# A change to a kernel

A Trainium2 kernel in Tile. Each change is traced through the code before it is run; then its result is given, and at the end why.

## The inputs

From the reference program:

~~~python
D_MODEL = 1024
BATCH = 1
SEQ = 1024
DEPTH = 2
RNN_WIDTH = 1024
RNN_BLOCKS = 16
RNN_CONV = 4
LRU_C = 8.0
NSA_HEADS = 16
NSA_KV_HEADS = 4
HEAD_DIM = 64
GQA_REP = NSA_HEADS // NSA_KV_HEADS
CMP_BLOCK = 32
CMP_STRIDE = 16
CMP_HIDDEN = 128
SLC_BLOCK = 64
SLC_TOPK = 4
WINDOW = 256
Q_CHUNK = 64
FORCE_BONUS = 1.0e4
ROPE_THETA = 500000.0
ROPE_DIM = HEAD_DIM // 4
SC_WIDTH = D_MODEL
SC_CONV = 3
D_FF = 2816
FFN_CONV = 3
EPS = 1e-6
NEG = -1e30
AB_SPLITS = (RNN_WIDTH, RNN_WIDTH, NSA_HEADS * HEAD_DIM) + (NSA_KV_HEADS * HEAD_DIM,) * 6 + (3 * NSA_HEADS,)
AB_IN = sum(AB_SPLITS)
AB_MIX = RNN_WIDTH + NSA_HEADS * HEAD_DIM
kernel_name = 'hybrid_rglru_nsa_shortconv_trunk'
~~~

The reference program's inputs, by name, type and shape:

~~~text
x: float32 [1, 1024, 1024]
c: float32 [1, 1024]
mod_w: float32 [2, 1024, 6144]
mod_b: float32 [2, 6144]
norm_mix_pre: float32 [2, 1024]
norm_mix_post: float32 [2, 1024]
norm_ffn_pre: float32 [2, 1024]
norm_ffn_post: float32 [2, 1024]
ab_w_in: float32 [1, 1024, 4656]
ab_conv_w: float32 [1, 4, 1024]
ab_conv_b: float32 [1, 1024]
lru_w_r: float32 [1, 16, 64, 64]
lru_b_r: float32 [1, 1024]
lru_w_i: float32 [1, 16, 64, 64]
lru_b_i: float32 [1, 1024]
lru_lam: float32 [1, 1024]
cmp_pe_k: float32 [1, 32, 64]
cmp_pe_v: float32 [1, 32, 64]
cmp_wk1: float32 [1, 2048, 128]
cmp_wk2: float32 [1, 128, 64]
cmp_wv1: float32 [1, 2048, 128]
cmp_wv2: float32 [1, 128, 64]
ab_w_out: float32 [1, 2048, 1024]
sc_w_in: float32 [1, 1024, 3072]
sc_conv_w: float32 [1, 3, 1024]
sc_conv_b: float32 [1, 1024]
sc_w_out: float32 [1, 1024, 1024]
ffn_w_gate: float32 [2, 1024, 2816]
ffn_w_up: float32 [2, 1024, 2816]
ffn_conv_w: float32 [2, 3, 2816]
ffn_conv_b: float32 [2, 2816]
ffn_w_down: float32 [2, 2816, 1024]
~~~

## The kernel

This version passes the check below. Parts that the changes do not touch are left out, as marked.

~~~python
import math
from contextlib import ExitStack
import itertools
import numpy as np
import concourse.bass as bass
import concourse.tile as tile
from concourse import mybir
from concourse._compat import with_exitstack
FT = mybir.dt.float32
FR = mybir.dt.float32r
BF = mybir.dt.bfloat16
AF = mybir.ActivationFunctionType
OP = mybir.AluOpType
# ... lines 14 to 17 left out
D = 1024
# ... lines 19 to 22 left out
FF = 2816
NF = FF // 128
# ... lines 25 to 28 left out
EPS = 1e-6
# ... lines 30 to 44 left out
def _unit_order():
# ... lines 46 to 48 left out
    for k in range(8):
        order += [("modk", k, h) for h in range(2)]
        order += [("ab", j) for j, after in zip((24, 25, 36), (1, 2, 3)) if after == k]
    later = mod(0, 2, 4, 3)
    ab = [("ab", 28), ("ab", 29), ("k1", 0), ("k1", 1)]
    ab += [("ab", j) for j in (26, 27, 32)] + [("v1", 0), ("v1", 1)]
    ab += [("ab", j) for j in (33, 16, 17, 18, 19, 20, 21, 22, 23, 34, 35)]
    ab += [("ab", 0), ("ab", 8)]
    for j in range(7):
        ab += [("ab", j + 1), ("lru", j), ("ab", 9 + j)]
    ab += [("lru", 7), ("ab", 30), ("ab", 31)]
    for n, u in enumerate(ab):
        order.append(u)
        if u[0] == "ab" and later and n > 0:
            order.append(later.pop(0))
# ... lines 64 to 66 left out
    def out(kind, n):
        for th in range(2):
            order.extend(kind + (dh, fp) for dh in range(2) for fp in range(n // 2))
    def ffn(i, mods):
        for f in range(NF):
            order.extend([("fg", i, f), ("fu", i, f)])
            for _ in range(2 if f % 8 == 7 else 1):
                if mods and f > 0:
                    order.append(mods.pop(0))
        order.extend(mods)
        out(("fd", i), NF)
    ffn(0, mod(0, 5) + mod(1, 1, 0))
    mods = mod(1, 2, 4, 3)
    for c in range(4):
        for us in ((8 + 2 * c, 16 + 2 * c), (9 + 2 * c, 17 + 2 * c), (2 * c, 2 * c + 1)):
            order.extend(("sc", u) for u in us)
            if c > 0 or us[0] > 8:
                order.extend(mods.pop(0) for _ in range(2))
# ... lines 85 to 89 left out
UNIT_AT = {u: i for i, u in enumerate(dict.fromkeys(UNITS))}
GATES = ("ab", 36)
# ... lines 92 to 96 left out
class K:
# ... lines 98 to 102 left out
    def pool(self, name, bufs=1, **kw):
        return self.tc.tile_pool(name=name, bufs=bufs, reuse_waits="tile", **kw)
# ... lines 105 to 107 left out
    def pool_sub(self, out, a, b):
        self.nc.gpsimd.tensor_tensor(out, a, b, op=OP.subtract)
# ... lines 110 to 127 left out
    def w_pump(self, ahead):
        upto = min(len(UNITS), self.w_next + ahead)
        while True:
            moved = False
            while self.w_dma_n < len(UNITS) and self.w_room():
# ... lines 133 to 142 left out
            while self.w_split_n < upto and self.w_split_n < self.w_dma_n:
# ... lines 144 to 153 left out
                st = self.w_st.pop(i)
                if UNITS[i] == GATES:
                    h3, s3 = (x.rearrange("p (k n) -> p k n", n=128) for x in (hi, st))
                    self.nc.scalar.copy(h3[:, :, :64], s3[:, :, :64])
                    self.pool_sub(h3[:, :, 64:], s3[:, :, :64], h3[:, :, :64].bitcast(FT))
# ... lines 159 to 163 left out
                self.nc.scalar.copy(hi, st)
                for c in (slice(0, 512), slice(512, 1024)):
                    self.pool_sub(lo[:, c], st[:, c], hi[:, c].bitcast(FT))
# ... lines 167 to 182 left out
    def w_free(self, i, pump=0):
        if _is_raw(UNITS[i]):
            self.w_done.add(i)
            self.w_st.pop(i)
        else:
            self.w_hl.pop(i)
# ... lines 189 to 191 left out
    def mod_unit(self, i, v, k):
# ... lines 193 to 200 left out
        if k == 7:
            macc = self.macc
            def columns():
                m = self.psbig().rearrange("p a (b n) -> p (a b) n", n=128)
# ... lines 205 to 209 left out
            self.mod_due.append(columns)
    def mods_here(self, limit=99):
        n = 0
        while n < limit and self.w_next < len(UNITS) and _is_mod(UNITS[self.w_next]):
            self.mod_unit(*UNITS[self.w_next][1:])
            n += 1
            if n % 8 == 5 and self.mod_due:
                self.mod_due.pop()()
        if self.mod_due:
            self.mod_due.pop()()
    def mod_col(self, gain, i, v):
        c = self.p_sm.tile([128, 8], FT, name="rowc", bufs=2)
        self.nc.vector.scalar_tensor_tensor(c, self.modc[:, i, v * 8:v * 8 + 8], 1.0, self.col(gain, 0, 8), op0=OP.add, op1=OP.mult)
        return c
    def row(self, out, gain, i, v):
        nc = self.nc
        c = self.mod_col(gain, i, v)
        for h in range(2):
            ps = self.ps1()
            for k in range(4):
                nc.tensor.transpose(ps[:, k * 128:(k + 1) * 128], c[:, 4 * h + k:4 * h + k + 1].to_broadcast([128, 128]), self.ident)
            nc.scalar.copy(out[:, h * 512:(h + 1) * 512], ps)
    def rstd(self, x, junk):
        nc = self.nc
        v = self.p_sm.tile([128, 1], FT, name="rs_v", bufs=8)
        nc.scalar.activation(junk, x, AF.Square, accum_out=v)
        nc.vector.tensor_scalar(v, v, 1.0 / D, EPS, op0=OP.mult, op1=OP.add)
        r = self.p_sm.tile([128, 1], FT, name="rs_r", bufs=8)
        nc.gpsimd.tensor_tensor(r, v, self.mhalf, op=OP.pow)
        return r
    def bnd1(self, tt, rowG, src, dst, x, last=False):
        nc = self.nc
        s = slice(tt * 128, (tt + 1) * 128)
        nc.sync.dma_start(x, src[s, :])
        y = self.y[tt]
        r = self.rstd(y, self.junk())
        nc.vector.tensor_tensor(y, y, rowG, op=OP.mult)
        nc.vector.scalar_tensor_tensor(x, y, r, x, op0=OP.mult, op1=OP.add)
        nc.sync.dma_start(dst[s, :], x)
        if not last:
            r = self.rstd(x, self.junk())
            nc.scalar.activation(y, x, AF.Copy, scale=r)
    def proj(self, w, ps, m=128, halves=(0, 1)):
        hi, lo = w
# ... lines 254 to 260 left out
    def split(self, hi, lo, x, eng="pool", act=True):
        if act:
            self.nc.scalar.copy(hi, x)
        else:
            self.nc.vector.tensor_copy(hi, x)
        if eng == "pool":
            self.pool_sub(lo, x, hi.bitcast(FT))
        else:
            self.nc.vector.tensor_tensor(lo, x, hi.bitcast(FT), op=OP.subtract)
    def y_tile(self, n, name="y"):
        return self.p_y.tile([128, 1024], FT, name=name, tag=f"y{n}")
    def run(self):
        nc, tc, ctx, aps = self.nc, self.tc, self.ctx, self.aps
        self.p_c = ctx.enter_context(tc.tile_pool(name="const", bufs=1))
        self.p_sm = ctx.enter_context(tc.tile_pool(name="small", bufs=2))
# ... lines 276 to 283 left out
        self.mhalf = self.p_c.tile([128, 1], FT, name="mhalf")
        nc.vector.memset(self.mhalf, -0.5)
# ... lines 286 to 288 left out
        self.d_x = [self.p_d.tile([T, D], FT, name=f"d_x{i}") for i in range(3)]
# ... lines 290 to 294 left out
        self.d_act = [self.p_d.tile([n, 128, T], FT, name=f"d_act{i}") for i, n in enumerate((NF, 8, NF))]
# ... lines 296 to 309 left out
    def mixer_ab_in(self, es, es_kv):
# ... lines 311 to 317 left out
        self.psbig = lambda: p_ps.tile([128, 2, 512], FT, name="mm")
        self.ps1 = lambda: p_ps.tile([128, 2, 512], FT, name="mm")[:, 0, :]
# ... lines 320 to 325 left out
        with self.pool("wkA0") as p:
            xs = []
            xt = p.tile([128, 8, T], FT, name="xt")
            self.new_macc = lambda v: self.p_sm.tile([128, D], FT, name="macc", bufs=1)
            self.p_w0, self.n0 = p, 2
            for tt in range(NT):
                xs.append(p.tile([128, D], FT, name="xs", bufs=8))
# ... lines 333 to 339 left out
            xps = [self.psbig() for _ in range(3)]
            mps = self.psbig()
# ... lines 342 to 344 left out
            opened, ks, mas, wait = {}, [], {}, []
            def x_tile(tt):
                x = xs[tt]
                r = self.rstd(x, h_lo[:, tt, :])
# ... lines 349 to 355 left out
                nc.scalar.copy(xt[:, :, tt * 128:(tt + 1) * 128], psf)
            def mod_k(k, h, ui, w):
# ... lines 358 to 379 left out
                wait.append(k)
            def h_k(k):
                sc, sh = A[:, k:k + 1], self.modc[:, 0, k:k + 1]
                hf = p.tile([128, D], FT, name="xs", bufs=8)
                nc.scalar.activation(h_hi[:, k, :], xt[:, k, :], AF.Identity, scale=sc, bias=sh)
                nc.scalar.activation(hf, xt[:, k, :], AF.Identity, scale=sc, bias=sh)
                for s in (slice(0, 512), slice(512, 1024)):
                    self.pool_sub(h_lo[:, k, s], hf[:, s], h_hi[:, k, s].bitcast(FT))
                ks.append(k)
                for want in opened:
                    part(want, k)
            def part(want, k):
# ... lines 392 to 396 left out
                for n, (st, mv, m) in enumerate(parts):
# ... lines 398 to 400 left out
            def next_unit():
# ... lines 402 to 405 left out
                else:
                    opened[u] = (ui, w, self.psbig())
                    for k in ks:
# ... lines 409 to 411 left out
            while UNITS[self.w_next][0] == "modk" or len(opened) < 3:
                while len(wait) > 1:
                    h_k(wait.pop(0))
                next_unit()
            while wait:
                h_k(wait.pop(0))
# ... lines 418 to 421 left out
        nc.scalar.activation(spt[:, 1], spt[:, 0], AF.Exp, scale=-1.0)
# ... lines 423 to 445 left out
        def later(n, f):
            due.append((self.tick + n, next(seq), f))
# ... lines 448 to 454 left out
        def unit(want, m=128):
            ui, w = self.w_get(want)
            ps = self.psbig()
# ... lines 458 to 460 left out
        def step():
# ... lines 462 to 480 left out
        def kc_unit(b, t):
            if t == 0:
                kcs[b] = []
                for e in range(2):
                    x = kcp.tile([128, NG, KCW], FR, name=f"kc{e}")
                    nc.vector.tensor_copy(x[:, :, T - 1:], z[:, None, :KCW - T + 1].to_broadcast([128, NG, KCW - T + 1]))
                    kcs[b].append(x)
            hi, lo = kcs[b]
            if b == 0:
                ui, _, ps = opened[("ab", 24 + t)]
                self.w_free(ui)
            else:
                ps = unit(("ab", 26 + t))
            for s in range(2):
                for o in range(2):
                    src = flat(ps)[64 * s:64 * s + 64, o:]
                    r = slice(64 * o, 64 * o + 64)
                    g = 2 * t + s
                    nc.scalar.copy(hi[r, g, :T - o], src)
                    nc.vector.tensor_tensor(lo[r, g, :T - o], src, hi[r, g, :T - o].bitcast(FT), op=OP.subtract)
            step()
        def compress(b):
            kc = kcs[b]
            us = [self.w_get(("k1" if b == 0 else "v1", i)) for i in range(2)]
            ps = self.psbig()
# ... lines 506 to 528 left out
            def second():
                ps = self.psbig()
                if b == 0:
                    hi, lo = w2["wk2"]
                    o = ps[:, 0, :256]
                    for n, (st, m) in enumerate(((hi, gh), (hi, gl_), (lo, gh))):
                        nc.tensor.matmul(o, st, m, start=(n == 0), stop=(n == 2))
                    o = o.rearrange("p (g n) -> p g n", g=NG)
                    for s in range(2):
                        r = slice(64 * s, 64 * s + 64)
                        nc.scalar.copy(bdk[0][r, :, r], o[r])
                        nc.vector.tensor_tensor(bdk[1][r, :, r], o[r], bdk[0][r, :, r].bitcast(FT), op=OP.subtract)
                else:
                    hi, lo = w2["wv2"]
                    for g in range(NG):
                        sl = slice(g * 64, g * 64 + 64)
                        for n, (st, m) in enumerate(((gh, hi), (gh, lo), (gl_, hi))):
                            nc.tensor.matmul(ps[:64, 0, sl], st[:, sl], m, start=(n == 0), stop=(n == 2))
                    o = ps[:64, 0, :256].rearrange("p (g n) -> p g n", g=NG)
                    for r in (slice(0, 64), slice(64, 128)):
                        nc.scalar.copy(vcmp[r, :, 0], o)
                        nc.vector.tensor_tensor(vcmp[r, :, 1], o, vcmp[r, :, 0].bitcast(FT), op=OP.subtract)
            return second
        def k_unit(b, t):
            ps = unit(("ab", (28 if b == 0 else 32) + t))
            hi, lo = big("t1", FR), big("t2", FR)
            nc.scalar.copy(hi, flat(ps))
            nc.vector.tensor_tensor(lo, flat(ps), hi.bitcast(FT), op=OP.subtract)
            for e, x in enumerate((hi, lo)):
                for s in range(2):
                    nc.sync.dma_start(self.d_k[b, 2 * t + s, e], x[64 * s:64 * s + 64].bitcast(FT))
            step()
# ... lines 561 to 563 left out
        ui, _, ps = opened[GATES]
        self.w_free(ui)
        gl, g2 = big("t4"), big("t6")
        nc.scalar.copy(g2[:64], flat(ps)[64:])
        nc.vector.tensor_tensor(gl[:64], flat(ps)[:64], g2[:64], op=OP.add)
        nc.scalar.activation(gl[:64], gl[:64], AF.Sigmoid)
        def gates_t():
            ps = self.psbig()
            for tt in range(NT):
                nc.tensor.transpose(ps[:, 0, tt * 64:(tt + 1) * 64], gl[:64, tt * 128:(tt + 1) * 128], self.ident[:64, :64])
            nc.scalar.copy(gates, ps[:, 0, :].rearrange("p (t c) -> p t c", c=64)[:, :, :48])
        later(3, gates_t)
        step()
# ... lines 577 to 591 left out
        def rope(rows, n):
            xs = []
            for x in range(2):
                a = rp.tile([128, T], FT, name=f"ra{x}")
                b = rp.tile([128, T], FT, name="ru")
                nc.sync.dma_start(a[:n], rows(x, 0))
                nc.sync.dma_start(b[:n], rows(x, 1))
                self.pool_add(a[:n], a[:n], b[:n])
                xs.append(a)
            c, s = cs[:n, 0], cs[:n, 1]
            for x in range(2):
# ... lines 603 to 606 left out
                nc.vector.tensor_tensor(t[:n], t[:n], u[:n], op=OP.subtract if x == 0 else OP.add)
# ... lines 608 to 610 left out
                nc.sync.dma_start(rows(x, 0), hi[:n].bitcast(FT))
                nc.sync.dma_start(rows(x, 1), lo[:n].bitcast(FT))
# ... lines 613 to 616 left out
        def q_cmp(j, qh, ql):
            g = j // 2
            ps = self.psbig()
# ... lines 620 to 625 left out
            nc.scalar.copy(sT, flat(ps))
            def trans():
                ps = self.psbig()
# ... lines 629 to 639 left out
                nc.vector.tensor_tensor(s3, s3, mx[:, :, None].to_broadcast([128, 16, NCMP]), op=OP.subtract)
# ... lines 641 to 656 left out
                dst = self.d_pg[g, :, :, 2 * (j % 2):2 * (j % 2) + 2, :].rearrange("t p s n -> p t (s n)")
                nc.sync.dma_start(dst, pg.rearrange("p (t n) -> p t n", t=NT))
# ... lines 659 to 685 left out
        for j in range(8):
            ps = unit(("ab", 16 + j))
            hi, lo = big("t1", FR), big("t2", FR)
            nc.scalar.activation(hi, flat(ps), AF.Copy, scale=0.125)
            nc.vector.scalar_tensor_tensor(lo, flat(ps), 0.125, hi.bitcast(FT), op0=OP.mult, op1=OP.subtract)
            for b, x in enumerate((hi, lo)):
# ... lines 692 to 694 left out
            step()
        def flush():
            while due:
# ... lines 698 to 700 left out
        def v_unit(b, t, vt, mk_vx):
            ps = unit(("ab", (30 if b == 0 else 34) + t))
            nc.scalar.copy(vt, flat(ps))
            def v_t():
                ps = self.psbig()
# ... lines 706 to 708 left out
                src = psf.rearrange("p t (g d) -> p g t d", g=2)
                for gg in range(2):
                    vx = mk_vx().rearrange("p (t e d) -> p t e d", t=NT, e=2)
                    nc.scalar.copy(vx[:, :, 0, :], src[:, gg])
                    nc.vector.tensor_tensor(vx[:, :, 1, :], src[:, gg], vx[:, :, 0, :].bitcast(FT), op=OP.subtract)
                    nc.sync.dma_start(self.d_v[b, 2 * t + gg], vx.rearrange("p t e d -> p (t e d)").bitcast(FT))
            later(2-b, v_t)
            step()
# ... lines 717 to 725 left out
        def conv(j):
            ps = unit(("ab", j))
# ... lines 728 to 730 left out
            nc.scalar.activation(xc, X, AF.Identity, scale=cw(3), bias=self.col("ab_cb", j))
# ... lines 732 to 735 left out
            step()
            return xc, xh, xl
        def gate(j):
            ps = unit(("ab", 8 + j))
            gg = big("t4")
            nc.scalar.activation(gg, flat(ps), AF.Gelu_apprx_tanh)
            step()
            return gg
        def rnn(j, xc, xh, xl, gg):
# ... lines 745 to 749 left out
            for e, bias in enumerate(("b_r", "b_i")):
                ps = self.psbig()
                w = slice(128 * e, 128 * e + 128)
                for n, (st, mv) in enumerate(((bh, xh), (bh, xl), (bl, xh))):
# ... lines 754 to 757 left out
                gt.append(t)
            r, i = gt
            th = big("t7")
            nc.scalar.activation(th, r, AF.Tanh, scale=sp8[:, 1, j:j + 1])
            a = r
            nc.scalar.activation(a, r, AF.Exp, scale=sp8[:, 0, j:j + 1])
            w = big("t8")
            nc.scalar.activation(w, a, AF.Square)
# ... lines 766 to 775 left out
        nxt = conv(0), gate(0)
        for j in range(7):
            (x, gg), x1 = nxt, conv(j + 1)
            rnn(j, *x, gg)
            nxt = x1, gate(j + 1)
        rnn(7, *nxt[0], nxt[1])
# ... lines 782 to 793 left out
    def load_k(self, g):
        ks = []
        for b in range(2):
# ... lines 797 to 799 left out
            ks.append(t.bitcast(FR))
        self.KV[g] = [ks, None]
    def load_v(self, g):
        vs = []
        for b in range(2):
            t = self.p_kv.tile([128, NT, 2, HD], FT, name=f"v{b}", bufs=1)
            self.nc.sync.dma_start(t.rearrange("p t e d -> p (t e d)"), self.d_v[b, g])
            vs.append(t.bitcast(FR))
# ... lines 808 to 816 left out
    def attention(self, es):
# ... lines 818 to 824 left out
        self.junk = lambda: p2.tile([128, D], BF, name="junk")
        mk_pb = lambda: p2.tile([128, 1024], FT, name="pb", bufs=4)
# ... lines 827 to 829 left out
        for f in (mk_pb, self.junk, mk_ol, mk_of, mk_oc):
            f()
        p2.tile([128, 512], FT, name="dummy", bufs=1)
        self.ps1 = lambda: p_dn.tile([128, 512], FT, name="dn")
# ... lines 834 to 837 left out
        def y_half(tt, h, ps):
# ... lines 839 to 841 left out
            else:
                nc.scalar.copy(y, ps)
                self.y_has.add((tt, h))
        def down_half(tt, h, ws, ah, al, s):
            ps = p_dn.tile([128, 512], FT, name="dn")
            n, last = 0, 3 * len(ws) - 1
            for f, (hi, lo) in enumerate(ws):
# ... lines 849 to 858 left out
        def filler(c, ws):
            tts = [qt for _, qt in self.order[8 * c:8 * c + 8]]
            rn_load(c, tts[0])
            for n, tt in enumerate(tts):
                if n < 7:
                    rn_load(c, tts[n + 1])
                t = rn.pop((c, tt))
                for h in range(2):
                    yield lambda h=h, t=t, tt=tt: down_half(tt, h, ws, t[:, :, 0, :], t[:, :, 1, :], slice(0, 128))
        def score_steps(st):
# ... lines 869 to 874 left out
            ks = KV[g][0]
# ... lines 876 to 878 left out
            for hp in range(2):
                mx = p.tile([128, 2, 4], FT, name="mx", bufs=3)
                sm = p.tile([128, 2, 2], FT, name="sm", bufs=3)
                for hh in range(2):
                    h = 2 * hp + hh
                    P = mk_pb() if qt >= 4 else p.tile([128, 512], FT, name="ps", bufs=4)
                    W = p.tile([128, 384], FT, name="pw", bufs=8)
                    st["P"].append(P)
                    st["W"].append(W)
                    def scores(h=h, hh=hh, P=P, W=W, mx=mx, sm=sm):
                        prev = -3e38
                        for c0 in range(0, nk, 512):
                            n = min(512, nk - c0)
                            ps = p_s.tile([128, 512], FT, name="s")
                            for e in range(2):
                                nc.tensor.matmul(ps[:, :n], q[:, h, :], ks[0][:, e, c0:c0 + n], start=(e == 0), stop=(e == 1))
                            acc = mx[:, hh, c0 // 512:c0 // 512 + 1]
                            nc.vector.tensor_tensor_reduce(out=P[:, c0:c0 + n], in0=ps[:, :n], in1=bt[:, c0:c0 + n], scale=1.0,
                                                           scalar=prev, op0=OP.add, op1=OP.max, accum_out=acc)
                            prev = acc
                        ps = p_s.tile([128, 512], FT, name="s")
                        for e in range(2):
                            nc.tensor.matmul(ps[:, :nw], q[:, h, :], ks[1][:, e, w0:nk], start=(e == 0), stop=(e == 1))
                        accw = mx[:, hh, 2:3]
                        nc.vector.tensor_tensor_reduce(out=W[:, :nw], in0=ps[:, :nw], in1=win[:, 384 - nw:], scale=1.0,
                                                       scalar=-3e38, op0=OP.add, op1=OP.max, accum_out=accw)
# ... lines 905 to 907 left out
                        nc.scalar.activation(P[:, :nk], P[:, :nk], AF.Exp, bias=mx[:, hh, li:li + 1], accum_out=sm[:, hh, 0:1])
                        nc.scalar.activation(W[:, :nw], W[:, :nw], AF.Exp, bias=accw, accum_out=sm[:, hh, 1:2])
                    yield scores
                def norm(hp=hp, sm=sm):
                    nc.vector.reciprocal(sm, sm)
                    nc.vector.tensor_tensor(sm, sm, gates[:, qt, 4 * g + 2 * hp:4 * g + 2 * hp + 2, 1:3], op=OP.mult)
                    for hh in range(2):
                        P, W = st["P"][2 * hp + hh], st["W"][2 * hp + hh]
# ... lines 916 to 918 left out
        def pv_steps(st):
# ... lines 920 to 923 left out
            tiles = {}
            O = p_o.tile([128, 4, 128], FT, name="o")
            last = len(items) - 1
            def tr(n):
# ... lines 928 to 930 left out
                for h in range(4):
                    if kind == "c":
                        src = pg[:, h, :]
                    elif kind == "s":
                        src = st["P"][h][:, k * 128:(k + 1) * 128]
                    else:
                        src = st["W"][h][:, k * 128 - w0:k * 128 - w0 + 128]
                    nc.tensor.transpose(ps[:m, h, :], src, self.ident)
                hi = p2.tile([128, 4, 128], FR, name="pth", bufs=3)
                nc.scalar.copy(hi[:m], ps[:m])
                if kind == "c":
                    nc.vector.tensor_tensor(hi[m:], ps[:m], hi[:m].bitcast(FT), op=OP.subtract)
                    tiles[n] = (hi, None)
                else:
                    lo = p2.tile([128, 4, 128], FR, name="ptl", bufs=3)
                    nc.vector.tensor_tensor(lo, ps, hi.bitcast(FT), op=OP.subtract)
                    tiles[n] = (hi, lo)
            def pv(n):
                kind, k = items[n]
                hi, lo = tiles.pop(n)
# ... lines 951 to 954 left out
                if lo is not None:
# ... lines 956 to 965 left out
            nc.scalar.copy(ol, O[64:])
# ... lines 967 to 970 left out
            nc.scalar.copy(oc[:, 0], of)
            nc.vector.tensor_tensor(oc[:, 1], of, oc[:, 0].bitcast(FT), op=OP.subtract)
# ... lines 973 to 983 left out
        for _ in score_steps_run(score_steps(cur)):
            pass
        for n, (g, qt) in enumerate(units):
# ... lines 987 to 991 left out
            nxt = None
            sc = iter(())
            if n + 1 < len(units):
                if units[n + 1][0] != g:
                    load_k(g + 1)
                nxt = unit_load(*units[n + 1])
                sc = score_steps(nxt)
# ... lines 999 to 1005 left out
            for _ in pvs:
                k += 1
                while done_s < ns and done_s * npv <= k * ns:
# ... lines 1009 to 1012 left out
                while done_f < nf and (done_f + 1) * npv <= (k + 1) * nf:
# ... lines 1014 to 1021 left out
            for h in range(2):
                down_half(qt, h, ws, oc[:, 0], oc[:, 1], slice(0, 128))
            if g == NG - 1:
                if n % 8 == 0:
                    rowG = self.p_sm.tile([128, D], FT, name="macc", bufs=1)
                    self.row(rowG, "mix_post0", 0, 2)
                    bx = self.p_kv.tile([128, 2, T], FT, name="k0", bufs=2)
                if nxt:
                    self.bnd1(qt, rowG, aps["x"], self.d_x[0], bx[:, n % 2, :])
                else:
                    self.last = (qt, rowG)
            cur = nxt
        for x in wsr[NG - 1] + wsa[NG - 1]:
            self.w_free(x[0])
    def rest(self, es):
# ... lines 1037 to 1041 left out
        self.psbig = lambda: p_ps.tile([128, 2, 512], FT, name="mm")
        self.ps1 = lambda: p_ps.tile([128, 512], FT, name="one", bufs=6)
        self.junk = lambda: p_j.tile([128, D], BF, name="junk")
        half = lambda h: slice(512 * h, 512 * h + 512)
# ... lines 1046 to 1048 left out
        def wsplit(src):
            hi, lo = p_x.tile([128, 512], FR, name="xh", bufs=10), p_x.tile([128, 512], FR, name="xl", bufs=10)
            nc.scalar.copy(hi, src)
            self.pool_sub(lo, src, hi.bitcast(FT))
            return hi, lo
        def pair_jobs(u1, u2, plain):
            self.mods_here()
            i1, s1 = self.w_get(u1)
            a11, a12 = s1[:, half(0)], s1[:, half(1)]
# ... lines 1058 to 1061 left out
            a21, a22 = s2[:, half(0)], s2[:, half(1)]
# ... lines 1063 to 1073 left out
            S1, S2, S3, S4 = S12[:, half(0)], S12[:, half(1)], S34[:, half(0)], S34[:, half(1)]
# ... lines 1075 to 1078 left out
            tt(S2, S1, a11, op=OP.subtract)
            yield
            wt[u1, "S2"] = wsplit(S2)
            tt(S3, a11, a21, op=OP.subtract)
            yield
            wt[u1, "S1"] = wsplit(S1)
            tt(S4, a12, S2, op=OP.subtract)
# ... lines 1086 to 1094 left out
        def out_jobs(u, th):
            self.mods_here()
            i, s = self.w_get(u)
            fp = u[-1]
            wt[u, 2 * fp] = wsplit(s[:, half(0)])
            yield
            wt[u, 2 * fp + 1] = wsplit(s[:, half(1)])
            self.w_free(i, 2)
            yield
        def phases():
            fg = lambda i: [(("fg", i, f), ("fu", i, f)) for f in range(NF)]
            sc = [p for c in range(4) for p in ((8 + 2 * c, 16 + 2 * c), (9 + 2 * c, 17 + 2 * c), (2 * c, 2 * c + 1))]
            out = lambda kind, n: [kind + (dh, fp) for _ in range(2) for dh in range(2) for fp in range(n // 2)]
            return [fg(0), out(("fd", 0), NF), [(("sc", a), ("sc", b)) for a, b in sc], out(("sco",), 8), fg(1), out(("fd", 1), NF)]
        def all_jobs():
            for n, us in enumerate(phases()):
                for m, u in enumerate(us):
                    for _ in (out_jobs(u, 0) if n % 2 else pair_jobs(*u, m < 2)):
# ... lines 1113 to 1115 left out
        def jobs_upto(n):
            while done[0] < n and next(jobs, None) is not None:
                done[0] += 1
        def job_count(n):
            return sum(2 * len(us) if m % 2 else 7 * len(us) - 6 for m, us in enumerate(phases()[:n]))
        BLK = {"B11": (0, 1), "B21": (2, 3), "B22": (4, 5), "T1": (6, 7), "T2": (8, 9), "T3": (11, 12), "T4": (13, 10)}
        hb = {}
        def new_blocks(names):
            for b in names:
                hb[b] = [slot(n, b).rearrange("p a (b n) -> p (a b) n", n=512) for n in BLK[b]]
        def temp(n, name):
            return slot(n, name, FT).rearrange("p a (b n) -> p (a b) n", n=512)
        def bsplit(b, k, x, dve=False):
            hi, lo = hb[b][0][:, k, :], hb[b][1][:, k, :]
            nc.scalar.copy(hi, x)
            if dve:
                nc.vector.tensor_tensor(lo, x, hi.bitcast(FT), op=OP.subtract)
            else:
                self.pool_sub(lo, x, hi.bitcast(FT))
        def trans(ps, th, k):
            for q in range(4):
                nc.tensor.transpose(ps[:, q * 128:(q + 1) * 128], self.y[4 * th + q][:, k * 128:(k + 1) * 128], self.ident)
        def affine(out, ps, AB, k):
            nc.vector.tensor_scalar(out, ps, AB[0][:, k:k + 1], AB[1][:, k:k + 1], op0=OP.mult, op1=OP.add)
        h1 = []
        def keep_first():
            h1[:] = [temp(12, "h11"), temp(13, "h21")]
        def h_first(th, AB, keep, ks=range(8)):
            for k in ks:
                if k % 4 == 0:
                    new_blocks(("B11", "B21")[k // 4:k // 4 + 1])
                    if keep and k == 0:
                        keep_first()
                ps = self.ps1()
                trans(ps, th, k)
                hf = h1[k // 4][:, k % 4, :] if keep else p_x.tile([128, 512], FT, name="hf", tag="xl" if k % 2 else "xh", bufs=10)
                affine(hf, ps, AB, k)
                bsplit(("B11", "B21")[k // 4], k % 4, hf, k % 2 == 0)
        def h_again(k):
            if k == 0:
                keep_first()
            hi, lo = (x[:, k % 4, :].bitcast(FT) for x in hb[("B11", "B21")[k // 4]])
            nc.vector.tensor_tensor(h1[k // 4][:, k % 4, :], hi, lo, op=OP.add)
        class Second:
            def __init__(s, th, AB):
                s.th, s.AB = th, AB
                new_blocks(("B22", "T1"))
                s.x12, s.x22, s.t1, s.b21, s.t4 = temp(10, "h12"), temp(11, "h22"), *h1, []
# ... lines 1164 to 1170 stand in the diff
                affine(x22, pb, s.AB, k + 4)
                bsplit("B22", k, x22)
                nc.scalar.activation(x12, pa, AF.Identity, scale=s.AB[0][:, k:k + 1], bias=s.AB[1][:, k:k + 1])
                s.sub(t1, x12, t1)
                bsplit("T1", k, t1, k % 2 == 1)
            def two(s, k):
                x12, x22, t1, b21 = (x[:, k, :] for x in (s.x12, s.x22, s.t1, s.b21))
                if k == 0:
                    new_blocks(("T2",))
                s.sub(x12, x22, x12)
                s.sub(x22, x22, t1)
                bsplit("T2", k, x22)
                s.t4.append(p_x.tile([128, 512], FT, name="t4", tag="xl" if k % 2 else "xh", bufs=10))
                s.sub(s.t4[k], b21, x22)
            def three(s, n):
                if n % 2 == 0:
                    new_blocks(("T4" if n else "T3",))
                for k in (2 * (n % 2), 2 * (n % 2) + 1):
                    if n < 2:
                        bsplit("T3", k, s.x12[:, k, :])
                    else:
                        bsplit("T4", k, s.t4[k])
        class Pair:
            def __init__(s, u, n, ts, post):
                s.u, s.n, s.ts, s.post = u, n, ts, post
                s.steps = iter((s.p1, s.e1, s.p2, s.e2, s.p6, s.e6, s.p5, s.e5, s.p7, s.e7, s.p3, s.e3, s.p4, lambda: None))
                s.left = 7
            def step(s):
                next(s.steps)()
                next(s.steps)()
                s.left -= 1
            def tiles(s, nU):
                s.G, U = self.y_tile(4 + s.n % 2, "G"), self.y_tile(6 + s.n % 2, "U")
# ... lines 1204 to 1225 stand in the diff
            def prod(s, ps, w, b, start, again=False):
                wh, wl = (x.rearrange("p (k n) -> p k n", n=128) for x in (wt.get if again else wt.pop)((s.u[0], w)))
                bh, bl = hb[b]
                n = 0
                for k in range(4):
                    for st, mv in ((wh, bh), (wh, bl), (wl, bh)):
                        nc.tensor.matmul(ps, st[:, k, :], mv[:, k, :], start=start and n == 0, stop=n == 11, skip_group_check=True)
                        n += 1
            def p1(s):
                s.a = self.ps1()
                s.prod(s.a, "A11", "B11", True)
            def e1(s):
                s.U, = s.tiles(1)
                nc.scalar.copy(s.G1, s.a)
            def p2(s):
                s.c = self.ps1()
                s.prod(s.c, "A12", "B21", True)
            def e2(s):
                nc.vector.tensor_tensor(s.G1, s.c, s.G1, op=OP.add)
            def p6(s):
                s.prod(s.a, "S2", "T2", False)
            def e6(s):
                nc.scalar.copy(s.G2, s.a)
            def p5(s):
                s.c = self.ps1()
                s.prod(s.c, "S1", "T1", True)
                s.post.g1(s)
            def e5(s):
                nc.scalar.copy(s.U, s.c)
            def p7(s):
                s.prod(s.a, "S3", "T3", False)
            def e7(s):
                nc.vector.tensor_tensor(s.U, s.a, s.U, op=OP.add)
            def p3(s):
                s.prod(s.c, "S4", "B22", False)
            def e3(s):
                nc.vector.tensor_tensor(s.G2, s.c, s.G2, op=OP.add)
            def p4(s):
                s.prod(s.a, "A22", "T4", False)
                s.post.g2(s)
        def up_phase(ph, ts, post, AB, extra):
            us = phases()[ph]
            base = job_count(ph)
            end = job_count(ph + 1)
            ps = [Pair(u, n, ts, post) for n, u in enumerate(us)]
            p0, p1 = ps[:2]
            jobs_upto(base + 4)
            for n in range(4):
# ... lines 1274 to 1287 stand in the diff
                jobs_upto(base + 9 + n)
            p0.sec_end()
            for n in range(4):
                p1.sec(n)
                h.three(n)
                jobs_upto(base + 13 + n)
            p1.sec_end()
            at = base + 8
            for n, p in enumerate(ps):
                if n < 2:
                    continue
                while p.left:
                    jobs_upto(min(at + 10, end + 8))
                    p.step()
                    at += 1
                    if n == len(ps) - 1:
                        extra(7 - p.left)
                post.end(p)
        acts = {}
        def act_load(d, n, th, fp):
            at = fp if th == 0 else 4 + (fp + 7) % 10 if n == NF else 4 + fp
            if at < 14 and fp < 10 or th == 0:
                t = slot(at, "act")
                hi, lo = t[:, 0, :], t[:, 1, :]
            else:
                hi, lo = (self.p_y.tile([128, 1024], FR, name="act", tag=f"y{6 + e}") for e in range(2))
# ... lines 1314 to 1320 stand in the diff
            r = half(h)
            nc.scalar.activation(acc[:, r], G[:, r], AF.Identity, scale=cw(2), bias=cb)
            for s in (1, 2):
                a, b = max(r.start, s), r.stop
                nc.vector.scalar_tensor_tensor(acc[:, a:b], G[:, a - s:b - s], cw(2 - s), acc[:, a:b], op0=OP.mult, op1=OP.add)
        class PostFfn:
            def __init__(s, i, d):
                s.i, s.d = i, d
            def conv(s, p, h):
                if not hasattr(p, "acc"):
                    p.acc = self.y_tile(p.n % 2, "acc")
                conv(p.acc, p.G, h, lambda k: self.col(f"ffn_cw{s.i}", k * NF + p.n), self.col(f"ffn_cb{s.i}", p.n))
            def g1(s, p):
                if p.ts[0] == 0:
                    s.conv(p, 0)
            def g2(s, p):
                if p.ts[0]:
                    s.conv(p, 0)
                s.conv(p, 1)
            def end(s, p):
                for h, u in ((p.ts[1], p.U), (p.ts[0], p.a)):
                    x = p.acc[:, half(h)]
                    nc.scalar.activation(x, x, AF.Silu)
                    nc.vector.tensor_tensor(x, x, u, op=OP.mult)
                nc.sync.dma_start(s.d[p.n], p.acc)
        class PostSc:
            def __init__(s, d):
                s.d, s.accs = d, {}
            def g1(s, p):
                pass
            def g2(s, p):
                pass
            def end(s, p):
                c, e = divmod(p.n, 3)
                tt = nc.vector.tensor_tensor
                if e < 2:
                    j = 2 * c + e
                    tt(p.G2, p.G2, p.U, op=OP.mult)
                    tt(p.G1, p.G1, p.a, op=OP.mult)
                    acc = s.accs[j] = self.y_tile(e, "acc")
                    for h in range(2):
                        conv(acc, p.G, h, lambda k: self.col("sc_cw", k * 8 + j), self.col("sc_cb", j))
                    return
                a, b = s.accs.pop(2 * c), s.accs.pop(2 * c + 1)
                b1, b2 = (b[:, half(h)] for h in p.ts)
                tt(b2, b2, p.U, op=OP.mult)
                tt(b1, b1, p.a, op=OP.mult)
                for h in range(2):
                    tt(a[:, half(h)], a[:, half(h)], p.G[:, half(h)], op=OP.mult)
                nc.sync.dma_start(s.d[2 * c], a)
                nc.sync.dma_start(s.d[2 * c + 1], b)
        def out_phase(ph, d, n, norm, src, dst, nxt):
            us = phases()[ph]
            base = job_count(ph)
            end = job_count(ph + 1)
            loads = iter([(th, fp) for th in range(2) for fp in range(n // 2)])
            at = 0
            def load_upto(th, fp):
                while (th, fp) not in loaded:
                    x = next(loads)
                    if x not in loaded:
                        act_load(d, n, *x)
                        loaded.add(x)
            self.mods_here()
            rowG = self.p_sm.tile([128, D], FT, name="macc", bufs=1)
# ... lines 1386 to 1404 stand in the diff
                    tail = 4 if (th, dh) == (1, 1) else 0
                    ws = {}
                    for f in range(n):
                        for a in range(6):
                            if (th, f + a) < (1, n):
                                x = (th, (f + a) // 2) if f + a < n else (th + 1, (f + a - n) // 2)
                                if x[0] < 2 and (dh == 1 or x[0] == th):
                                    load_upto(*x)
                        jobs_upto(min(base + at + 8, end + (4 if nxt else 0)))
                        u = us[at // 2]
                        ws[f] = wt.pop((u, f))
                        at += 1
                        if f < n - tail:
# ... lines 1418 to 1430 stand in the diff
                        keep(ps, th, dh, q)
# ... lines 1432 to 1440 stand in the diff
        def mods_of(i, gain, v_sc, v_sh):
            return self.mod_col(gain, i, v_sc), self.modc[:, i, v_sh * 8:v_sh * 8 + 8]
# ... lines 1443 to 1449 stand in the diff
        AB = mods_of(0, "ffn_pre0", 4, 3)
        h_first(1, AB, True, range(2))
        self.bnd1(*self.last, aps["x"], self.d_x[0], slot(6, "x", FT)[:, 0, :])
        jobs_upto(4)
        h_first(1, AB, True, range(2, 8))
        up_phase(0, (1, 0), PostFfn(0, self.d_act[0]), AB, acts_ahead(self.d_act[0], NF))
        AB = out_phase(1, self.d_act[0], NF, ("ffn_post0", 0, 5), self.d_x[0], self.d_x[1], (1, "mix_pre1", 1, 0))
        up_phase(2, (0, 1), PostSc(self.d_act[1]), AB, acts_ahead(self.d_act[1], 8))
        AB = out_phase(3, self.d_act[1], 8, ("mix_post1", 1, 2), self.d_x[1], self.d_x[2], (1, "ffn_pre1", 4, 3))
        up_phase(4, (0, 1), PostFfn(1, self.d_act[2]), AB, acts_ahead(self.d_act[2], NF))
        out_phase(5, self.d_act[2], NF, ("ffn_post1", 1, 5), self.d_x[2], aps["out"], None)
def score_steps_run(it):
    for f in it:
        f()
        yield
@with_exitstack
def trunk_kernel(ctx, tc, aps, stop_after=None, dbg=None):
    K(ctx, tc, aps, stop_after, dbg).run()
def _cols_of(v):
    v = np.asarray(v, np.float32)
    return v.reshape(-1, 128).T
def host_arrays(inp):
    f = lambda k: np.asarray(inp[k], np.float32)
    cols = np.zeros((128, NCOL), np.float32)
    def put(name, a):
        o, n = COL[name]
        cols[:, o:o + n] = a
    put("c", _cols_of(f("c")[0]))
    for i in range(2):
        put(f"mod_b{i}", _cols_of(f("mod_b")[i]))
        for a, b in (("mix_pre", "norm_mix_pre"), ("mix_post", "norm_mix_post"),
                     ("ffn_pre", "norm_ffn_pre"), ("ffn_post", "norm_ffn_post")):
            put(f"{a}{i}", _cols_of(f(b)[i]))
        put(f"ffn_cw{i}", np.concatenate([_cols_of(f("ffn_conv_w")[i, k]) for k in range(3)], 1))
        put(f"ffn_cb{i}", _cols_of(f("ffn_conv_b")[i]))
    put("ab_cw", np.concatenate([_cols_of(f("ab_conv_w")[0, k]) for k in range(4)], 1))
    put("ab_cb", _cols_of(f("ab_conv_b")[0]))
    put("b_r", _cols_of(f("lru_b_r")[0]))
    put("b_i", _cols_of(f("lru_b_i")[0]))
    put("lam", _cols_of(f("lru_lam")[0]))
    put("pe_k", _cols_of(f("cmp_pe_k")[0]))
    put("pe_v", _cols_of(f("cmp_pe_v")[0]))
    put("sc_cw", np.concatenate([_cols_of(f("sc_conv_w")[0, k]) for k in range(3)], 1))
    put("sc_cb", _cols_of(f("sc_conv_b")[0]))
# ... lines 1494 to 1512 left out
    for s in range(2):
        r = slice(64 * s, 64 * s + 64)
        lru[:, r, 64 * s:64 * s + 64] = wr[s::2]
        lru[:, r, 128 + 64 * s:192 + 64 * s] = wi[s::2]
    ab = f("ab_w_in")[0]
    ab = np.concatenate([ab, np.zeros((D, 4736 - ab.shape[1]), np.float32)], 1)
    srcs = {"ab": ab, "sc": f("sc_w_in")[0]}
    rows = f("ab_w_out")[0]
# ... lines 1521 to 1524 left out
    for u, i in UNIT_AT.items():
# ... lines 1526 to 1530 left out
        elif u[0] == "abo":
            wu[i] = rows[u[1] * 128:(u[1] + 1) * 128]
        elif u[0] in ("fd", "sco"):
            w = fd[u[1]] if u[0] == "fd" else f("sc_w_out")[0]
            dh, fp = u[-2:]
            w = w[fp * 256:(fp + 1) * 256, dh * 512:(dh + 1) * 512]
# ... lines 1537 to 1547 left out
def kernel(**inputs):
# ... lines 1549 to 1556 left out
    aps["out"] = nc.dram_tensor("out_0_dram", (T, D), FT, kind="ExternalOutput").ap()
# ... lines 1558 to 1560 left out
    return r.results[0]["out_0_dram"].reshape(1, T, D)
~~~

## The check

Each version is built for the chip and then run in the instruction-level simulator with its race detector on. The run must end, and the outputs must be finite and agree with the reference within bounds. A version can fail by a data race, a semaphore race, a deadlock, NaN or inf, wrong values, a read of memory that it has not written, or a refusal by the build. The simulator fills memory that was never written with NaN and refuses most reads of bytes that still belong to an earlier tile. Tile gives a tile its slot at its first write; tiles of one tag take their slots in the order in which the code first writes them, while other ready work may be reordered; a deadlock over slots is found when the kernel is built. The race detector takes semaphore waits and drains, with what follows from them, as order. Queue order serves between TensorE's matmuls and transposes, except in the row-tile case below; on another engine it does not order a compute instruction's write after an earlier compute instruction's read, whatever the distance. It also counts as data races, when nothing orders them, two engines on one PSUM bank and 32-partition quadrant, reads included; two matmuls from different row tiles of one tiling mode into one bank and quadrant; and two Pool instructions in which different Q7 cores both read or both write the same 16 partitions, the cores being counted from each operand's start partition. A wait on an engine's compute instruction covers its earlier compute instructions. Most reads of SBUF or PSUM bytes last written under another tensor's name are refused, padding included.

## Change 1, to the kernel above

~~~diff
--- before.py
+++ after.py
@@ -1164,7 +1164,8 @@
             def sub(s, o, a, b):
                 nc.vector.tensor_tensor(o, a, b, op=OP.subtract)
             def one(s, k):
-                pa, pb = self.ps1(), self.ps1()
+                ps = self.psbig()
+                pa, pb = ps[:, 0, :], ps[:, 1, :]
                 trans(pb, s.th, k + 4)
                 trans(pa, s.th, k)
                 x12, x22, t1 = s.x12[:, k, :], s.x22[:, k, :], s.t1[:, k, :]
@@ -1204,22 +1205,23 @@
                 s.G1, s.G2 = (s.G[:, half(h)] for h in s.ts)
                 return [U[:, half(h)] for h in range(nU)]
             def pre(s, n):
-                if n == 0:
-                    s.U1, s.U2 = s.tiles(2)
-                    s.a, s.b = self.ps1(), self.ps1()
                 w, b = (("A11", "B11"), ("A21", "B11"), ("A12", "B21"), ("A22", "B21"))[n]
-                ps, o = ((s.a, s.G2), (s.b, s.U2), (s.a, s.G1), (s.b, s.U1))[n]
-                s.prod(ps, w, b, n < 2, True)
-                nc.scalar.copy(o, ps)
+                ps = self.ps1()
+                s.prod(ps, w, b, True, True)
+                if n < 2:
+                    s.ab = getattr(s, "ab", []) + [ps]
+                    return
+                if n == 2:
+                    s.U1, = s.tiles(1)
+                o = (s.G1, s.U1)[n - 2]
+                nc.scalar.copy(o, s.ab[n - 2])
+                nc.vector.tensor_tensor(o, ps, o, op=OP.add)
             def sec(s, n):
-                if n == 0:
-                    s.a, s.b = self.ps1(), self.ps1()
                 w, b = (("A12", "B22"), ("A22", "B22"), ("A11", "T1"), ("A21", "T1"))[n]
-                s.prod((s.a, s.b)[n % 2], w, b, n < 2)
+                s.prod(s.ab[n % 2], w, b, False)
             def sec_end(s):
-                nc.vector.tensor_tensor(s.G2, s.a, s.G2, op=OP.add)
-                nc.vector.tensor_tensor(s.U2, s.b, s.U2, op=OP.add)
-                s.a, s.U = s.U1, s.U2
+                nc.scalar.copy(s.G2, s.ab[0])
+                s.a, s.U = s.U1, s.ab[1]
                 s.post.g1(s)
                 s.post.g2(s)
                 s.post.end(s)
@@ -1274,14 +1276,9 @@
                 p0.pre(n)
                 jobs_upto(base + 5 + n)
             h = Second(ts[1], AB)
-            p1.pre(0)
-            h.one(0)
-            p1.pre(1)
-            h.one(1)
-            h.one(2)
-            p1.pre(2)
-            h.one(3)
-            p1.pre(3)
+            for n in range(4):
+                h.one(n)
+                p1.pre(n)
             for n in range(4):
                 p0.sec(n)
                 h.two(n)
@@ -1314,7 +1311,10 @@
             v = lambda x: x.rearrange("p (f t) -> p f t", f=2)
             nc.sync.dma_start(v(lo.bitcast(FT)), d[2 * fp:2 * fp + 2, :, half(th)].rearrange("f p t -> p f t"))
             nc.scalar.copy(hi, lo.bitcast(FT))
-            self.pool_sub(lo, lo.bitcast(FT), hi.bitcast(FT))
+            if th == 0 and fp > 3:
+                nc.vector.tensor_tensor(lo, lo.bitcast(FT), hi.bitcast(FT), op=OP.subtract)
+            else:
+                self.pool_sub(lo, lo.bitcast(FT), hi.bitcast(FT))
             for e in range(2):
                 acts[th, 2 * fp + e] = (v(hi)[:, e, :], v(lo)[:, e, :])
         def conv(acc, G, h, cw, cb):
@@ -1386,19 +1386,34 @@
             self.row(rowG, *norm)
             AB = mods_of(*nxt) if nxt else None
             self.y = [None] * NT
-            between = []
+            between = {}
             def mm(ps, th, dh, f, q, w):
                 for k, (st, mv) in enumerate(((0, 0), (0, 1), (1, 0))):
                     nc.tensor.matmul(ps[q], acts[th, f][st][:, q * 128:(q + 1) * 128], w[mv],
                                      start=f == 0 and k == 0, stop=f == n - 1 and k == 2, skip_group_check=True)
+            ss = {}
             def keep(ps, th, dh, q):
                 tt = 4 * th + q
                 if dh == 0:
                     self.y[tt] = self.y_tile(q)
-                nc.scalar.copy(self.y[tt][:, half(dh)], ps[q])
+                    ss[tt] = self.p_sm.tile([128, 2], FT, name="ss", bufs=8)
+                nc.scalar.activation(self.junk()[:, :512], ps[q], AF.Square, accum_out=ss[tt][:, dh:dh + 1])
+                nc.vector.tensor_tensor(self.y[tt][:, half(dh)], ps[q], rowG[:, half(dh)], op=OP.mult)
+                if dh == 0:
+                    nc.vector.tensor_scalar(ss[tt][:, 0:1], ss[tt][:, 0:1], 1.0 / D, EPS, op0=OP.mult, op1=OP.add)
             def norms(tt):
                 x = self.y_tile(4 + tt % 2, "x") if tt < 4 else slot(9 + 2 * (tt % 2), "x", FT)[:, 0, :]
-                self.bnd1(tt, rowG, src, dst, x, nxt is None)
+                rows = slice(tt * 128, (tt + 1) * 128)
+                nc.sync.dma_start(x, src[rows, :])
+                v, y = ss.pop(tt), self.y[tt]
+                nc.vector.scalar_tensor_tensor(v[:, 0:1], v[:, 1:2], 1.0 / D, v[:, 0:1], op0=OP.mult, op1=OP.add)
+                r = self.p_sm.tile([128, 1], FT, name="rs_r", bufs=8)
+                nc.gpsimd.tensor_tensor(r, v[:, 0:1], self.mhalf, op=OP.pow)
+                nc.vector.scalar_tensor_tensor(x, y, r, x, op0=OP.mult, op1=OP.add)
+                nc.sync.dma_start(dst[rows, :], x)
+                if nxt:
+                    r = self.rstd(x, self.junk())
+                    nc.scalar.activation(y, x, AF.Copy, scale=r)
             for th in range(2):
                 for dh in range(2):
                     ps = [self.ps1() for _ in range(4)]
@@ -1418,13 +1433,11 @@
                             for q in range(4):
                                 mm(ps, th, dh, f, q, ws[f])
                             ws.pop(f)
-                        for _ in range(1 if n == NF else 2):
-                            if between and th == 1:
-                                between.pop(0)()
+                        if th == 1:
+                            for g in between.pop(f, ()):
+                                g()
                         if nxt and n == NF and (th, dh) == (1, 1) and 8 <= f < 16:
                             h_again(f - 8)
-                    while between:
-                        between.pop(0)()
                     for q in range(4):
                         for f in sorted(ws):
                             mm(ps, th, dh, f, q, ws[f])
@@ -1432,9 +1445,12 @@
                         if dh == 1 and th == 1:
                             norms(4 + q)
                     if (th, dh) == (0, 1):
-                        between += [lambda: None] + [lambda tt=tt: norms(tt) for tt in range(4)]
+                        at_norm, at_h = ((1, 2, 3, 4), range(7, 15)) if n == NF else ((0, 0, 1, 1), (3, 3, 4, 4, 5, 5, 6, 6))
+                        for i, f in enumerate(at_norm):
+                            between.setdefault(f, []).append(lambda i=i: norms(i))
                         if nxt:
-                            between += [lambda k=k: h_first(0, AB, n < NF, ks=(k,)) for k in range(8)]
+                            for k, f in enumerate(at_h):
+                                between.setdefault(f, []).append(lambda k=k: h_first(0, AB, n < NF, ks=(k,)))
             acts.clear()
             loaded.clear()
             return AB
@@ -1443,7 +1459,7 @@
         loaded = set()
         def acts_ahead(d, n):
             def extra(step):
-                for fp in {2: (0, 1), 4: (2,)}.get(step, ()):
+                for fp in {1: (0, 1), 2: (2, 3)}.get(step, ()):
                     act_load(d, n, 0, fp)
                     loaded.add((0, fp))
             return extra
~~~

### Trace

**Step 1. The hunks in order.**
- `one`: `pa` and `pb` move from two "one" banks (tag of 6) to the two halves of one "mm" tile.
- `pre`/`sec`/`sec_end`: the first products stay open in `s.ab`. `tiles(1)` replaces `tiles(2)`, and `s.U` becomes a PSUM tile.
- `up_phase`: `h.one(n)` and `p1.pre(n)` now alternate.
- `act_load`: the residual of th 0, fp > 3 goes to VectorE.
- `keep`/`norms`: sums of squares are taken from PSUM into `ss` (bufs=8), and `rowG` is applied while evacuating.
- `between`: a list becomes a dict keyed by f.
- `acts_ahead`: `{2: (0, 1), 4: (2,)}` becomes `{1: (0, 1), 2: (2, 3)}`.

**Step 2. Do the two halves of the "mm" tile collide in `one`?** A [128,2,512] fp32 tile is 4 KiB per partition, two banks. `affine(x22, pb, ...)` on VectorE reads bank 1, and `nc.scalar.activation(x12, pa, ...)` reads bank 0. The Trainium skill's page on PSUM puts a collision in one bank and quadrant, so these reads are apart. The next trip's transposes wait for both readers when the slot is reused. No path from those readers leads back to the next transposes. Closed.

**Step 3. Do the held accumulators give the right sums?**
- `pre(0)`: bank ab[0] = A11·B11, start=True. `pre(1)`: ab[1] = A21·B11.
- `pre(2)`: a new bank holds A12·B21. `tiles(1)` sets G, G1, G2 and U1, G1 is copied from ab[0], and the new bank is added. `pre(3)` does the same for U1 with ab[1] and A22·B21.
- `sec(0)` and `sec(2)` add A12·B22 and A11·T1 to ab[0] with start=False. T1 = h12 − h11, so ab[0] ends as A11·h12 + A12·h22, which is G2.
- ab[1] ends likewise as A21·h12 + A22·h22, the second U.

Each [128,512] fp32 tile fills one bank, so no other group's start clears its bits. The ScalarE read in the middle is allowed once synchronised, and Tile orders the later matmul behind it.

**Step 4. Are there enough "one" banks?** p0 holds two, p1 holds two, and each `pre(2)`/`pre(3)` uses a passing one. That is at most six against `bufs=6`. p0's passing banks free after VectorE adds them, independently of p1. Even a later slot wait would depend only on p0.sec, which needs `h.one` through "mm", not through the waiting bank. No cycle appears.

**Step 5. Is the PSUM `s.U` legal in the consumers?** `PostFfn.end` multiplies SBUF `x` by `u`, one PSUM input. `PostSc.end` for p0 and p1 (n=0,1, so e=0,1) does `tt(p.G2, p.G2, p.U, ...)`, again one. `p.a` is SBUF U1. Nothing writes `p.U`. Legal.

**Step 6. `act_load` on VectorE.** The output `lo` is float32r, and the two inputs are same-shape SBUF views of one slot or of two y tiles. The in-place overlap is exact. No new byte is touched.

**Step 7. `keep` and `norms`.** ScalarE writes `accum_out` into column dh, and VectorE reads the same bank; Tile serialises the two engines. At dh=0, column 0 becomes s0/D + EPS. At `norms`, s1/D is added before column 1 is popped, so v is the mean square plus EPS. The squares come from `ps`, before `rowG`, as in `bnd1`. Eight `ss` tiles cover tt 0 to 7. The work matches.

**Step 8. Does `between` run everything?** For n=22 the keys are 1–4 and 7–14, inside range(22). For n=8 they are 0,1 and 3–6, inside range(8). All are popped in (th, dh) = (1, 0). The y0–y3 tiles are rewritten only by the `keep` at the end of that pass, after `h_first(0)` has read them.

**Step 9. `acts_ahead`, slots first.** `extra(7 - p.left)` runs within the last pair. Step 1 follows p1 and e1, the last use of B11 (slots 0,1). Step 2 follows p2 and e2, the last use of B21 (slots 2,3). For th 0, `at = fp`, so fp 0,1 take slots 0,1 and fp 2,3 take slots 2,3. The slots are free in time.

**Step 10. `acts_ahead`, source data. Are rows 2·fp and 2·fp+1 of `d` written by then?** The load reads `d[2 * fp:2 * fp + 2, :, half(th)]`.
- FFN phases, 22 pairs: fp=3 reads d[6], d[7]. `nc.sync.dma_start(s.d[p.n], p.acc)` wrote them at pairs 6 and 7, and the last pair is 21. Good.
- Short-conv phase, `up_phase(2, ...)`, with `acts_ahead(self.d_act[1], 8)`: 12 pairs. Writes occur only when e == 2: pair 2 writes d[0], d[1]; pair 5 writes d[2], d[3]; pair 8 writes d[4], d[5]; pair 11 (c=3) writes d[6], d[7] through `nc.sync.dma_start(s.d[2 * c], a)` and its twin.

The last pair is n=11. Its loop runs `p.step()` then `extra(...)` while `p.left`, and only afterwards `post.end(p)`. At step 2 of pair 11, `act_load(d, 8, 0, 3)` issues the read of d[6:8]. The write of those rows comes after seven steps, later in program order. The old table stopped at fp=2, rows up to 5, written at pair 8.

**Step 11. Can scheduling or a reload rescue it?** Tile derives dependencies from program order, so the later stores wait for this read as a write after a read. The stores themselves need p3 and p4 of pair 11, also later. `loaded.add((0, fp))` marks (0, 3), and `if x not in loaded` in `load_upto` skips it, so the stale tile reaches the matmuls at f=6,7 of th 0. `d_act1` is its own DRAM tile, [8,128,T], and the only printed writer of rows 6 and 7 is the `PostSc.end` above. The bytes are therefore never written at the read.

**Step 12. Weighing.** The premature load of d_act[1] rows 6 and 7 is certain on every schedule. Steps 2 to 9 found nothing else. The first event should be a read of never-written DRAM; if the simulator only notices its filling, the same fault would appear as NaN in `hi` and `lo`. The forecast is a read of unwritten memory, with NaN the nearest alternative.

Verdict before the run: it reads memory that it has not written, or goes out of bounds (chance of passing: 4 in 100).

### Result

The version produced NaN or inf.

~~~text
NonfiniteError: d_act1_84 has 131072 nan elements, 100%
~~~

## Trying a fix

Steps 10 and 11 already found it. `d_act1` is the short-convolution buffer, and the 131072 elements, all NaN, are 2 × 128 × 512: rows 6 and 7, one half, read by fp 3 at step 2 of pair 11, before `PostSc.end` stores them.

~~~diff
--- before.py
+++ after.py
@@ -1460,5 +1460,5 @@
         def acts_ahead(d, n):
             def extra(step):
-                for fp in {1: (0, 1), 2: (2, 3)}.get(step, ()):
+                for fp in {1: (0, 1), 2: (2, 3) if n == NF else (2,)}.get(step, ()):
                     act_load(d, n, 0, fp)
                     loaded.add((0, fp))
~~~

With n = 8 only fp 0 to 2 are loaded ahead, rows 0 to 5, stored by pairs 2, 5 and 8. The pair (0, 3) stays out of `loaded`, so `load_upto` reads rows 6 and 7 after the last store. The FFN phases keep fp 3, whose rows come from pairs 6 and 7. No tile is added and slot 3 is free by then. The remaining risk is a fault in the held accumulators or the rewritten norms that this NaN hid. Chance of passing: 87 in 100.

The patched version passed the check.

The run confirms that holding fp 3 back in the eight-row phase ends the NaN, and that the held accumulators and rewritten norms bring out no second fault in this check; no hunk was run alone, and the patched version was not run on a chip. The patch cures the fault. It gives up only the early load of fp 3 in the short-convolution phase. Both FFN phases keep it, and no other printed place needs mending.

## Why change 1 failed

The rule comes from the code: a row of `d` may be loaded early only if the `end` that stores it came before in program order. Tile then keeps the load behind the store; a load placed first stays first. Before the change the table stopped at fp 2, rows up to 5, stored at pair 8, which protected the short-convolution phase. A chip would load whatever that DRAM held, so its results would be wrong too unless that happened to be the right rows (not run).

The trace in hindsight. Step 10 decided it, and step 11 holds that nothing later reloads the rows. The run reported the fault as NaN, the form that step 12 put second to "a read of unwritten memory"; that settles its open doubt. Step 12 placed that NaN in `hi` and `lo`; the message names the source, `d_act1`.

Step 6 is false where it says the views are "of one slot or of two y tiles". The VectorE branch needs th 0, and `or th == 0` always takes the slot there; the y tiles arise only for th 1. Step 7 is false where it says that s1/D is added "before column 1 is popped": in `norms`, `ss.pop(tt)` comes first and takes the whole tile out of the dict; the sum it gives still holds. Step 8 is false where it says that the y0–y3 tiles "are rewritten only by the `keep`": where `nxt` is set, `norms` also rewrites them in that pass, by `nc.scalar.activation(y, x, AF.Copy, scale=r)`. It does so at keys before those of `h_first`, as it must, so the order of the work stands. Step 2's "No path" and step 4's bank count concern Tile's slot order, and a deadlock over slots is found when the kernel is built, before a message such as this one; the patched version, which keeps those hunks, was built and passed.

To carry over. When a prefetch from DRAM is moved earlier or widened, list for each consumer phase which call stores the last rows it reads, and check that store precedes the load in program order; one table shared by phases of different length needs the check for each.
